# A change to a kernel

A Trainium2 kernel in raw Bass. Each change is traced through the code before it is run; then its result is given, and at the end why.

## The inputs

From the reference program:

~~~python
D_MODEL = 1024
BATCH = 1
SEQ = 256
DEPTH = 1
D_MIX = D_MODEL
ATTN_HEAD_DIM = 64
ATTN_HEADS = (D_MIX // 2) // ATTN_HEAD_DIM
ATTN_KV_HEADS = 2
ATTN_WIDTH = ATTN_HEADS * ATTN_HEAD_DIM
ATTN_KV_WIDTH = ATTN_KV_HEADS * ATTN_HEAD_DIM
WINDOW = 128
BLOCK = 128
ROPE_THETA = 10000.0
GLA_HEADS = 4
GLA_WIDTH = D_MIX - ATTN_WIDTH
GLA_DV = GLA_WIDTH // GLA_HEADS
GLA_DK = GLA_DV // 2
GLA_QK_WIDTH = GLA_HEADS * GLA_DK
GLA_GATE_RANK = 16
GLA_GATE_TAU = 16.0
GLA_CHUNK = 64
D_FF = 2816
PLE_DIM = 256
EPS = 1e-6
IN_SIZES = (ATTN_WIDTH, ATTN_KV_WIDTH, ATTN_KV_WIDTH,
            GLA_QK_WIDTH, GLA_QK_WIDTH, GLA_WIDTH, GLA_GATE_RANK, GLA_WIDTH)
D_IN = sum(IN_SIZES)
DEPTH_2 = 2
N_AB_LAYERS = (DEPTH_2 + 1) // 2
N_C_LAYERS = DEPTH_2 // 2
M_HEADS = 4
M_QK_DIM = 64
M_V_DIM = 128
M_CHUNK = 64
GATE_SOFTCAP = 15.0
G_HEADS = 4
G_K_DIM = 128
G_V_DIM = 128
G_CHUNK = 64
SHORT_CONV = 4
C_HEADS = 8
C_K_DIM = D_MODEL // C_HEADS
C_V_DIM = D_MODEL // C_HEADS
C_CHUNK = 32
def setup_inputs(seed=0):
    out = dict(first_inputs(seed))
    for name, value in second_inputs(seed + 1).items():
        if name != "x":
            out[name + "_2"] = value
    return out
def setup_inputs(seed=0):
    import zlib
    import numpy as np
    out = dict(_drawn_inputs(seed))
    spreads = {}
    factors = {'q_norm': 6.104,
     'k_norm': 5.215,
     'attn_sinks': 31.34,
     'ple_gate_norm': 3.801,
     'ffn_conv_b_2': 2.739}
    for name, (base, spread) in spreads.items():
        noise = np.random.default_rng([zlib.crc32(name.encode()), seed]).standard_normal(out[name].shape)
        drawn = base * np.exp(spread * noise) if base else spread * noise
        out[name] = __import__('jax').numpy.asarray(drawn.astype(out[name].dtype))
    for name, factor in factors.items():
        out[name] = (out[name] * factor).astype(out[name].dtype)
    return out
~~~

## The kernel

This version passes the check below. Parts that the changes do not touch are left out, as marked.

~~~python
from contextlib import ExitStack
import numpy as np
import concourse.bass as bass
from concourse import mybir
F32 = mybir.dt.float32
F32R = mybir.dt.float32r
U32 = mybir.dt.uint32
ALU = mybir.AluOpType
ACT = mybir.ActivationFunctionType
AX_X = mybir.AxisListType.X
P = 128
SEQ = 256
NT = SEQ // P
D = 1024
KC = D // P
F = 2816
FC = F // P
GROUP = 256
GROUPS = F // GROUP
BANK = 512
# ... lines 21 to 23 left out
EPS = 1e-6
# ... lines 25 to 30 left out
def shape_constants():
    j = np.arange(P)[:, None]
    i = np.arange(P)[None, :]
    parts = {"ident": (j == i), "upper": (j <= i)}
# ... lines 35 to 57 left out
    def did(self, engine, name):
        assert name not in self.made, name
        self.count[engine] = self.count.get(engine, 0) + 1
        self.made[name] = (f"{engine}_done", self.count[engine])
        return self.sem(f"{engine}_done"), 1
    def after(self, name):
        if self.numbered is None:
            return self.sem("pe_done"), 1
        s, n = self.numbered[name]
        return self.sem(s), n
def build(nc, A, out, numbered, stop=None):
    const_at, _ = shape_constants()
    ctx = ExitStack()
    with ctx:
        steps = Steps(nc, ctx, numbered)
        after = steps.after
# ... lines 74 to 80 left out
        xh = sb("xh", [P, KC, SEQ], F32R)
        xl = sb("xl", [P, KC, SEQ], F32R)
        hidh = sb("hidh", [P, 2, 2, SEQ], F32R)
        hidl = sb("hidl", [P, 2, 2, SEQ], F32R)
# ... lines 85 to 90 left out
        psum = ctx.enter_context(nc.psum_tensor("psum", [P, 8, BANK], F32))
        class Columns:
            def __init__(self, tile):
                self.tile, self.n = tile, 0
            def take(self, n, parts=P):
                a = self.tile[0:parts, self.n:self.n + n]
                self.n += n
                assert self.n <= self.tile.shape[1], self.n
                return a
        few = Columns(small)
        def bank(b, a=0, n=BANK):
            return psum[:, b, a:a + n]
# ... lines 103 to 108 left out
        nrm = arena[:, 11776:13824].rearrange("p (t d) -> p t d", t=NT)
        emb = arena[:, 0:2048].rearrange("p (t d) -> p t d", t=NT)
        sgm = arena[:, 2048:4096].rearrange("p (t d) -> p t d", t=NT)
# ... lines 112 to 114 left out
        lo_done = sem("lo_done")
        used = sem("used")
# ... lines 117 to 119 left out
        hid_lo = sem("hid_lo")
# ... lines 121 to 123 left out
        params = sem("params")
        x_in = [sem(f"x_in{t}") for t in range(NT)]
        ident_in = sem("ident_in")
# ... lines 127 to 140 stand in the diff
            gain_at[name] = (n, counts[n % 2])
        def pool_gain(pool, name):
            n, _ = gain_at[name]
            if n >= 2:
                pool.wait_ge(*after(GAINS[n - 2][2]))
            at = 0
            for v in GAINS[n][1]:
# ... lines 148 to 160 left out
        FFN = SWIGLU + CONVFF
        first_slot, total_slots = {}, 0
        for part, slots in PARTS:
            first_slot[part] = total_slots
            total_slots += slots
        def sp_slot(sp, s, i, shape, parts):
            if not (isinstance(i, int) and s + RING * i < RING):
                sp.wait_ge(lo_done, 2 * (s - RING) + 2 + 2 * RING * i)
# ... lines 169 to 173 left out
        def sp_gate_up(sp, s, i, n, g):
            wg, wu, _ = FFN[n]
# ... lines 176 to 204 left out
        def split_hi(act, p, shape=(4, 512), i=0):
# ... lines 206 to 209 left out
            r, hi, _ = piece_of(p, shape)
            nc.scalar.activation(hi, r, ACT.Copy).then_inc(hi_done, 1)
        def split_lo(dve, p, shape=(4, 512), i=0):
            dve.wait_ge(hi_done, p + 1 + 2 * RING * i)
            r, hi, lo = piece_of(p, shape)
            nc.vector.tensor_tensor(lo, r, hi.bitcast(F32), ALU.subtract).then_inc(lo_done, 1)
        def weights(p, a, b):
            return (whi[:, p % RING, 0:a * b].rearrange("p (a b) -> p a b", a=a),
                    wlo[:, p % RING, 0:a * b].rearrange("p (a b) -> p a b", a=a))
        def three(pe_out, sh, sl, mh, ml, start, stop):
            nc.tensor.matmul(pe_out, sh, mh, start=start, stop=False, skip_group_check=True)
            nc.tensor.matmul(pe_out, sh, ml, start=False, stop=False, skip_group_check=True)
            return nc.tensor.matmul(pe_out, sl, mh, start=False, stop=stop, skip_group_check=True)
        def pe_turn(pe, X, t, b, to, tile, ready):
            pe.wait_ge(*after(ready))
            for c in range(4):
                last = nc.tensor.transpose(bank(to, c * P, P), tile[:, t, b * BANK + c * P:b * BANK + c * P + P], ident)
            last.then_inc(*steps.did("pe", f"{X}.T{t}{b}"))
# ... lines 228 to 230 left out
        def act_turn(act, X, t, b, at):
            src, hi, _ = turned(t, b, at)
            act.wait_ge(*after(f"{X}.T{t}{b}"))
            nc.scalar.activation(hi, src, ACT.Copy).then_inc(*steps.did("act", f"{X}.xh{t}{b}"))
        def dve_turn(dve, X, t, b, at):
            src, hi, lo = turned(t, b, at)
            dve.wait_ge(*after(f"{X}.xh{t}{b}"))
            nc.vector.tensor_tensor(lo, src, hi.bitcast(F32), ALU.subtract).then_inc(*steps.did("dve", f"{X}.xl{t}{b}"))
        half_power = few.take(64)
        def pool_rstd(pool, name, total, n, count, scratch):
            nc.gpsimd.tensor_scalar(scratch, total, 1.0 / count, EPS, ALU.mult, ALU.add)\
                .then_inc(*steps.did("pool", f"{name}.mean"))
            pool.wait_ge(*after(f"{name}.mean"))
            nc.gpsimd.tensor_tensor(scratch, scratch, half_power[:, 0:n], ALU.pow)\
                .then_inc(*steps.did("pool", name))
        ADD = {"ffn0": 0.5, "mix0o": 1.0, "ffn1": 0.5}
        POST = {"abo": "abp", "ffn2": "ffn2p", "hgo": "hgp", "ffn3": "ffn3p"}
# ... lines 248 to 256 stand in the diff
        def product_ready(prev, t, b):
            if (t, b) == (1, 1):
# ... lines 259 to 326 stand in the diff
                nc.vector.tensor_tensor(cut(nrm, t, b), bank(2 * t + b), g[:, b * BANK:b * BANK + BANK], ALU.mult)\
                    .then_inc(*steps.did("dve", f"{prev}.p{t}{b}"))
# ... lines 329 to 404 stand in the diff
        def pe_piece(pe, p, hi, lo, start, i=0, tile=None):
            pe.wait_ge(lo_done, p + 1 + 2 * RING * i)
            wh, wl = weights(p, 1, D)
            for t, b in BANKS:
                if tile in (None, t):
                    tok, col = slice(t * P, t * P + P), slice(b * BANK, b * BANK + BANK)
# ... lines 411 to 428 stand in the diff
                wait_turned(pe, part, 0)
# ... lines 430 to 436 stand in the diff
        def pe_unit(pe, p, rows=(), columns=(), shape=(4, 512), which=(0, 1, 2, 3), tile=None):
            for k in which:
                pe.wait_ge(lo_done, p + k + 1)
                wh, wl = weights(p + k, shape[0] // 2, shape[1])
                for kk in range(2):
                    kc = 2 * k + kk
                    for c0, c1, outs, starts in rows:
                        for t in range(NT) if tile is None else (tile,):
                            tok = slice(t * P, t * P + P)
                            last = three(outs[t], xh[:, kc, tok], xl[:, kc, tok], wh[:, kk, c0:c1], wl[:, kk, c0:c1],
# ... lines 447 to 450 left out
                if tile != 0:
                    last.then_inc(used, 1)
# ... lines 453 to 455 left out
        def splits(split, eng, p, shape=(4, 512), which=(0, 1, 2, 3)):
            for k in which:
                split(eng, p + k, shape)
        def pe_gate_up(pe, n, g, q, p, i):
            if not isinstance(g, int) or n * GROUPS + g >= 2:
                pe.wait_ge(hid_lo, g + n * GROUPS - 1)
            for k in range(4):
                if isinstance(g, int) and g == 0 and k % 2 == 0:
                    wait_turned(pe, f"ffn{n}", k // 2)
                pe.wait_ge(lo_done, p + k + 1 + 2 * RING * i)
                wh, wl = weights(p + k, 2, 512)
                for kk in range(2):
                    kc = 2 * k + kk
                    for c in range(2):
                        for j in range(2):
                            col = slice(256 * j + 128 * c, 256 * j + 128 * c + 128)
# ... lines 472 to 474 left out
                last.then_inc(used, 1)
        def pe_down(pe, n, g, q, p, i):
            pe.wait_ge(hid_lo, g + n * GROUPS + 1)
            for c in range(2):
                pe_piece(pe, p + c, hidh[:, q, c, :], hidl[:, q, c, :], False, i)
        def pe_ffn(pe, n):
# ... lines 481 to 484 left out
            for b in range(4):
                nc.tensor.matmul(bank(b), zero_r[:, :], xh[:, 0:2, :], start=True, stop=True, skip_group_check=True)
            def body(i):
                for half in range(2):
                    q = p + 4 + 6 * half
                    pe_gate_up(pe, n, i * 2 + half + 1, (half + 1) % 2, q, i)
                    pe_down(pe, n, i * 2 + half, half, q + 4, i)
            ffn_loop(pe, body)
# ... lines 493 to 504 stand in the diff
            G0 = n * GROUPS
            first = isinstance(g, int) and g == 0
            act.wait_ge(used, p + 2 * RING * i - (0 if first else 2))
# ... lines 508 to 516 left out
            act.wait_ge(conv_all, g + (G0 - 2 * GROUPS) + 1)
# ... lines 518 to 520 left out
        def dve_hidden(dve, n, g, q, i):
# ... lines 522 to 527 left out
            dve.wait_ge(conv_mid, g + (G0 - 2 * GROUPS) + 1)
            for k, done in ((1, conv_one), (0, conv_all)):
                if k == 0:
                    dve.wait_ge(conv_one, g + (G0 - 2 * GROUPS) + 1)
# ... lines 532 to 549 left out
        def act_ffn(act, n, following):
            p = 2 * first_slot[f"ffn{n}"]
            def body(i):
                for half in range(2):
                    q, g = p + 4 + 6 * half, i * 2 + half
                    early = 4 if isinstance(g, int) and g == 0 else 2
# ... lines 556 to 575 left out
            tail_splits(13)
            act_hid_hi(act, n, g, 0, b + 16, 0)
# ... lines 578 to 584 stand in the diff
                for half in range(2):
                    q, g = p + 4 + 6 * half, i * 2 + half
                    early = 4 if isinstance(g, int) and g == 0 else 2
                    for k in range(early):
                        split_lo(dve, q + k, i=i)
                    dve_hidden(dve, n, g, half, i)
                    for k in range(early, 4):
# ... lines 592 to 607 left out
            tail_splits(13)
            dve_hid_lo(dve, n, g, 0)
# ... lines 610 to 616 stand in the diff
            if st in ("ple", "ab"):
                first_pieces(split, eng, st, (4, 5))
        def first_pieces(split, eng, st, which):
            for k in which if st in stages else ():
                if st in ("ple", "ab"):
                    first, shape = (2 * first_slot["emb"], (2, D)) if st == "ple" else (2 * first_slot["ab"], (8, 16))
                    split(eng, first + k, shape if k < 2 else (4, 512) if st == "ab" else (2, D))
                else:
                    split(eng, 2 * first_slot[st] + k)
# ... lines 626 to 692 left out
        def dve_a_sums(dve):
            sq = sqa.rearrange("p (t n) -> p t n", t=NT)
            ss = a_ss.rearrange("p (t k) -> p t k", t=NT)
# ... lines 696 to 698 left out
        def dve_a_rows(dve):
# ... lines 700 to 716 left out
            for name, n, out_, heads in (("k", kn, kr, 2), ("q", qn, qr, 8)):
# ... lines 718 to 721 left out
                lo, hi = slice(0, 32), slice(32, 64)
# ... lines 723 to 927 left out
        def dve_level_l(dve, X, n, half, q, k, e, l, ready=()):
# ... lines 929 to 1106 left out
        def dve_mix0(dve):
# ... lines 1108 to 1139 left out
            for t in range(NT):
                dve_turn(dve, "mix0o", t, 1, 6 + t)
            out_splits(split_lo, dve, "mix0o", (7,))
            first_pieces(split_lo, dve, "ffn1", (0, 1))
        def pe_turn_p(pe):
            for c in range(2):
                for t in range(NT):
                    last = nc.tensor.transpose(bank(6, c * 256 + t * P, P), p_rows[:, t, c * P:c * P + P], ident)
# ... lines 1148 to 1158 stand in the diff
            p = 2 * first_slot["emb"]
            for c in range(2):
                pe.wait_ge(lo_done, p + c + 1)
# ... lines 1162 to 1168 stand in the diff
            pe_out_last(pe, "ple")
        def made(t):
            return psum[:, 4 + 2 * t:6 + 2 * t, :]
        def act_ple(act):
            total = emb_sums[0]
            act.wait_ge(used, 2 * first_slot["ple"])
            for t in range(NT):
                nc.scalar.activation(rows(sgm[:, t, :]), made(t), ACT.Square, accum_out=total[:, t:t + 1])\
# ... lines 1177 to 1183 stand in the diff
            for t in range(NT):
                pool.wait_ge(*after(f"emb.ss{t}"))
                pool_rstd(pool, f"emb.r{t}", total[:, t:t + 1], 1, D, r[:, t:t + 1])
        def dve_ple(dve):
            _, r = emb_sums
            g = gain_of(dve, "emb")
            for t in range(NT):
                dve.wait_ge(*after(f"emb.r{t}"))
# ... lines 1192 to 1198 stand in the diff
        Y = {"dk": arena[:, 0:1024], "dq": arena[:, 1024:2048], "dv": arena[:, 2048:3072], "mqk": arena[:, 8192:9216]}
        krow, qrow, vb = arena[:, 3072:4096], arena[:, 4096:5120], arena[:, 5120:6144]
        kb, kbT, kT2, qT2 = arena[:, 6144:7168], arena[:, 7168:8192], arena[:, 0:1024], arena[:, 1024:2048]
# ... lines 1202 to 1223 left out
        def pe_conv_unit(pe, name, ready=()):
# ... lines 1225 to 1228 left out
        def act_conv_first(act, name):
            act.wait_ge(used, ab_p[name] + 4)
            b = conv_banks(name)
            for c in range(4):
                last = nc.scalar.activation(Y[name][:, c * 256:c * 256 + 256], bank(b[c // 2], (c % 2) * 256, 256), ACT.Identity,
                                            scale=conv_tap(name, 3, c))
            last.then_inc(*steps.did("act", f"{name}.c3"))
        def dve_conv_rest(dve, name):
            b = conv_banks(name)
            for k in (2, 1, 0):
                dve.wait_ge(*after(f"{name}.c{k + 1}"))
                lag = 3 - k
                for c in range(4):
                    y = Y[name][:, c * 256 + lag:c * 256 + 256]
                    last = nc.vector.scalar_tensor_tensor(y, bank(b[c // 2], (c % 2) * 256, 256 - lag), conv_tap(name, k, c), y,
                                                          ALU.mult, ALU.add)
                last.then_inc(*steps.did("dve", f"{name}.c{k}"))
        def act_conv_silu(act, name):
            act.wait_ge(*after(f"{name}.c0"))
# ... lines 1248 to 1254 stand in the diff
                        for kk in range(4):
                            kc = 4 * m + kk
                            tok = slice(t * P, t * P + P)
                            last = three(bank(7, t * 16, 16), xh[:, kc, tok], xl[:, kc, tok], wh[:, kk, :], wl[:, kk, :],
                                         start=(kc == 0 and t == 0), stop=(kc == KC - 1))
                        if t == 1:
                            last.then_inc(used, 1)
                pe_unit(pe, ab_p["mv"], rows=[(0, 512, [bank(0), bank(1)], (True, True))], which=(k,), tile=t)
            pe_between(pe, "ab", piece)
            pe_conv_unit(pe, "mqk")
        def dve_gates(dve):
            dve.wait_ge(used, ab_p["small"] + 2)
            z, src = by_t(gz), bank(7, 0, 32).rearrange("p (t n) -> p t n", t=NT)
            b = spread["ab_m_gate_bias_2"].unsqueeze(1).broadcast_to([P, NT, 8])
            nc.vector.tensor_tensor(z[:, :, 0:8], src[:, :, 0:8], b, ALU.add).then_inc(*steps.did("dve", "gate.if"))
            dt = spread["ab_g_dt_bias_2"].unsqueeze(1).broadcast_to([P, NT, 4])
            nc.vector.tensor_tensor(z[:, :, 8:12], src[:, :, 8:12], dt, ALU.add).then_inc(*steps.did("dve", "gate.a"))
            nc.vector.tensor_copy(z[:, :, 12:16], src[:, :, 12:16]).then_inc(*steps.did("dve", "gate.b"))
        def act_gates(act):
            act.wait_ge(*after("gate.b"))
            nc.scalar.activation(by_t(gth), by_t(gz)[:, :, 0:8], ACT.Tanh, scale=1.0 / 15.0).then_inc(*steps.did("act", "gate.th"))
# ... lines 1276 to 1279 left out
            nc.scalar.activation(e[:, :, 4:8], e[:, :, 4:8], ACT.Exp, scale=-1.0).then_inc(*steps.did("act", "gate.ea"))
            nc.scalar.activation(e[:, :, 0:4], by_t(gcap)[:, :, 4:8], ACT.Exp, scale=-1.0).then_inc(*steps.did("act", "gate.ef"))
# ... lines 1282 to 1768 left out
        h_at, h_cross = (arena[:, 9216:10240], hq[0]), arena[:, 10240:10752]
        h_sil = (arena[:, 10752:11776], hk[0])
# ... lines 1771 to 1777 stand in the diff
        H_BANK = {0: 0, 1: 4, 2: 2, 3: 6, 4: 2, 5: 6, 6: 6, 7: 2}
        LEVEL_BANK = (0, 4)
        O_BANK = (2, 6)
        LEVEL_ORDER = [8, 0, 1, 2, 3, 4, 5, 6, 7]
        LEAD = 2
        AFTER = [1, 1, 1, 2, 1, 2, 1, 1, 2, 1, 1, 1, 2, 1, 2, 2, 0, 0]
        H_STEPS = [(u, n) for u in range(2) for n in LEVEL_ORDER]
        def pieces_after(g):
            first = LEAD + sum(AFTER[:g])
# ... lines 1787 to 1789 left out
        def dve_bounds(dve):
            nc.vector.tensor_tensor(lb_d, lb_logits[:, 8:16], lb_logits[:, 0:8], ALU.subtract).then_inc(*steps.did("dve", "lb.d"))
        def act_bounds(act):
            act.wait_ge(*after("lb.d"))
            nc.scalar.activation(lb, lb_d, ACT.Sigmoid).then_inc(*steps.did("act", "lb.s"))
            nc.scalar.activation(rest, lb_d, ACT.Sigmoid, scale=-1.0).then_inc(*steps.did("act", "lb.rest"))
# ... lines 1796 to 1798 left out
        def act_h_forget(act, u):
            act.wait_ge(used, hu(HF[u]) + 4)
            f = wide2(H_BANK[HF[u]])
            nc.scalar.activation(hb[u], f, ACT.Sigmoid).then_inc(*steps.did("act", f"hf{u}.s"))
            nc.scalar.activation(hk[u], f, ACT.Sigmoid, scale=-1.0).then_inc(*steps.did("act", f"hf{u}.k"))
# ... lines 1804 to 1806 left out
            for x in range(4):
                t = slice(x * SEQ, x * SEQ + SEQ)
                col = slice(4 * u + x, 4 * u + x + 1)
# ... lines 1810 to 1892 left out
        def dve_h_exponents(dve, m):
            u, n = divmod(m, 8)
            ready = [f"hb{u}{x}" for x in range(4)] + ([f"h{(m - 2) // 8}.l{(m - 2) % 8}"] if m >= 2 else [])
            dve_level_x(dve, f"h{u}", n, ALL_LEVELS[n], hb[u], h_e[u][n % 2], ready)
        def dve_h_decayed(dve, m):
            u, n = divmod(m, 8)
            if m >= 2:
                v, k = divmod(m - 2, 8)
                ready = [f"h{v}.P{k}"]
            else:
                ready = []
# ... lines 1904 to 1917 left out
        def act_h_square(act, u):
            act.wait_ge(*after(f"h{u}.O"))
            b = O_BANK[u]
            nc.scalar.activation(by_t(h_sq[u]), psum[:, b:b + 2, :], ACT.Square).then_inc(*steps.did("act", f"ho{u}.sq"))
        def act_h_rstd(act, u):
            act.wait_ge(*after(f"ho{u}.ss"))
            nc.scalar.activation(h_r[u], h_ss[u], ACT.Ln, scale=1.0 / P, bias=eps_col).then_inc(*steps.did("act", f"ho{u}.lr"))
            act.wait_ge(*after(f"ho{u}.lr"))
            nc.scalar.activation(h_r[u], h_r[u], ACT.Exp, scale=-0.5).then_inc(*steps.did("act", f"ho{u}.r"))
        def dve_h_sums(dve, u):
            dve.wait_ge(*after(f"ho{u}.sq"))
            nc.vector.tensor_reduce(h_ss[u], h_sq[u].rearrange("p (k d) -> p k d", d=P), AX_X, ALU.add).then_inc(*steps.did("dve", f"ho{u}.ss"))
        def dve_h_out_gain(dve, u):
# ... lines 1931 to 1933 left out
            nc.vector.tensor_tensor(mix[:, :, 512 * u:512 * u + 512], psum[:, b:b + 2, :],
                                    g[:, 512 * u:512 * u + 512].unsqueeze(1).broadcast_to([P, NT, 512]), ALU.mult)\
                .then_inc(*steps.did("dve", "hg.last" if u else "ho0.g"))
        def dve_h_out_gate(dve, u, t):
            dve.wait_ge(*after("hg.last" if u else "ho0.g"))
# ... lines 1939 to 1942 left out
                last = nc.vector.scalar_tensor_tensor(m, m, h_r[u][:, 4 * t + x:4 * t + x + 1], tok_head(h_sil[u])(t, x),
                                                      ALU.mult, ALU.mult)
# ... lines 1945 to 1952 stand in the diff
                    pe.wait_ge(*after("hs1"))
                    for t in range(NT):
                        pe_turn(pe, "hgo", t, 0, 6 + t, mix, f"hgo.m0{t}")
# ... lines 1956 to 2084 left out
        def pool_params(pool):
# ... lines 2086 to 2102 left out
            for dst, src in loads:
                pool.dma_start(dst, src).then_inc(params, 16)
# ... lines 2105 to 2121 left out
                at += n
            last.then_inc(*steps.did("dve", "params"))
        STAGES = ["ffn0", "mix0", "ffn1", "ple", "ab", "ffn2", "hg", "ffn3"]
# ... lines 2125 to 2131 stand in the diff
        def _(sp):
            sp.dma_start(h[:, 0, :], A["x"][0, 0:P, :]).then_inc(x_in[0], 16)
            for st in stages:
                if st.startswith("ffn"):
                    sp_ffn(sp, int(st[3]))
                elif st == "mix0":
                    sp_mix0(sp)
                else:
                    for part in {"ple": ("emb", "ple"), "ab": ("ab", "abo"), "hg": ("hg", "hgo")}[st]:
# ... lines 2141 to 2143 left out
            for t, b in BANKS:
                sp.wait_ge(*after(f"{last}.h{t}{b}"))
                sp.dma_start(cut(o, t, b), cut(h, t, b)).then_inc(out_sem, 16)
            sp.wait_ge(out_sem, 64)
        @block.gpsimd
        def _(pool):
            nc.gpsimd.memset(half_power, -0.5).then_inc(*steps.did("pool", "half_power"))
            gains = iter([g[0] for g in GAINS])
            next_gain(pool, gains)
            pool.wait_ge(*after("half_power"))
            for prev, st in steps_of:
# ... lines 2155 to 2166 left out
                if st == "ple":
# ... lines 2168 to 2170 left out
                if st == "ab":
                    pool_ab(pool, gains)
                if st == "hg":
                    pool_hg(pool, gains)
# ... lines 2175 to 2180 stand in the diff
                if st and st.startswith("ffn"):
                    act_ffn(act, int(st[3]), following[st])
                if st == "mix0":
                    act_mix0(act)
                if st == "ple":
                    act_ple(act)
                if st == "ab":
                    act_ab(act)
                if st == "hg":
                    act_hg(act)
        @block.vector
        def _(dve):
            nc.vector.memset(zero_r[:, :].bitcast(F32), 0.0).then_inc(*steps.did("dve", "zero_r"))
            nc.vector.memset(ones, 1.0).then_inc(*steps.did("dve", "ones"))
            nc.vector.memset(eps_col, EPS).then_inc(*steps.did("dve", "eps_col"))
# ... lines 2196 to 2209 left out
        def _(pe):
# ... lines 2211 to 2224 left out
def kernel(**inputs):
# ... lines 2226 to 2231 left out
    def program(numbered):
        nc = _bacc.Bacc("TRN2", target_bir_lowering=False, num_devices=1)
        A = {name[3:]: nc.dram_tensor(name, a.shape, _mybir.dt.from_np(a.dtype), kind="ExternalInput").ap()
# ... lines 2235 to 2237 left out
    _, numbering = program(None)
    nc, _ = program(numbering)
    r = _run(nc, [arrays], core_ids=[0])
    return r.results[0]["out_0"]
~~~

## The check

Each version is built for the chip and then run in the instruction-level simulator with its race detector on. The run must end, and the outputs must be finite and agree with the reference within bounds. A version can fail by a data race, a semaphore race, a deadlock, NaN or inf, wrong values, a read of memory that it has not written, or a refusal by the build. The simulator fills memory that was never written with NaN and refuses most reads of bytes that still belong to an earlier tile.

## Change 1, to the kernel above

~~~diff
--- before.py
+++ after.py
@@ -127,14 +127,14 @@
         gains_in = [sem(f"gain_in{n}") for n in range(2)]
         out_sem = sem("stored")
         ng = A["norm_gains_2"]
-        GAINS = [("ffn0", [A["ffn1_norm"][0]], "ffn0.w11"), ("mix0", [A["mix_norm"][0]], "mix0.w11"),
-                 ("ffn1", [A["ffn2_norm"][0]], "ffn1.w11"), ("emb", [A["ple_norm"][0]], "emb.e1"),
-                 ("ple", [A["ple_gate_norm"][0]], "ple.w11"),
-                 ("ab", [ng[0, 0]], "ab.w11"), ("abh", [A["ab_m_norm_2"][0], A["ab_g_norm_2"][0]], "ab.last"),
+        GAINS = [("ffn0", [A["ffn1_norm"][0]], "ffn0.n11"), ("mix0", [A["mix_norm"][0]], "mix0.n11"),
+                 ("ffn1", [A["ffn2_norm"][0]], "ffn1.n11"), ("emb", [A["ple_norm"][0]], "emb.e1"),
+                 ("ple", [A["ple_gate_norm"][0]], "ple.n11"),
+                 ("ab", [ng[0, 0]], "ab.n11"), ("abh", [A["ab_m_norm_2"][0], A["ab_g_norm_2"][0]], "ab.last"),
                  ("abp", [ng[0, 1]], "abo.p11"),
-                 ("ffn2", [ng[0, 2]], "ffn2.w11"), ("ffn2p", [ng[0, 3]], "ffn2.p11"),
-                 ("hg", [ng[1, 0]], "hg.w11"), ("hgh", [A["c_norm_2"][0]], "hg.last"), ("hgp", [ng[1, 1]], "hgo.p11"),
-                 ("ffn3", [ng[1, 2]], "ffn3.w11"), ("ffn3p", [ng[1, 3]], "ffn3.p11")]
+                 ("ffn2", [ng[0, 2]], "ffn2.n11"), ("ffn2p", [ng[0, 3]], "ffn2.p11"),
+                 ("hg", [ng[1, 0]], "hg.n11"), ("hgh", [A["c_norm_2"][0]], "hg.last"), ("hgp", [ng[1, 1]], "hgo.p11"),
+                 ("ffn3", [ng[1, 2]], "ffn3.n11"), ("ffn3p", [ng[1, 3]], "ffn3.p11")]
         gain_at, counts = {}, [0, 0]
         for n, (name, parts, last_use) in enumerate(GAINS):
             counts[n % 2] += 16 * len(parts)
@@ -248,9 +248,10 @@
         TILE_FIRST = ("mix0", "ple", "ab")
         BANKS = [(t, b) for t in range(NT) for b in range(2)]
         sums = {}
+        eps_col, few_exp = few.take(1), few.take(1)
         def row_sums(X):
             if X not in sums:
-                sums[X] = (few.take(4), few.take(NT), few.take(NT))
+                sums[X] = (few.take(4), few.take(NT))
             return sums[X]
         def cut(tile, t, b):
             return tile[:, t, b * BANK:b * BANK + BANK]
@@ -259,68 +260,113 @@
                 return used, 2 * (first_slot[prev] + dict(PARTS)[prev])
             return after(f"{prev}.acc{t}{b}")
         def act_squares(act, src, total, t, b, done):
-            nc.scalar.activation(cut(nrm, t, b), src, ACT.Square, accum_out=total[:, 2 * t + b:2 * t + b + 1])\
+            nc.scalar.activation(cut(nrm, t, b), src, ACT.Square, scale=float(D) ** -0.5, accum_out=total[:, 2 * t + b:2 * t + b + 1])\
                 .then_inc(*steps.did("act", done))
         def act_between(act, prev, X):
+            post = prev in POST
             def product_squares(t, b):
-                if prev in POST:
-                    act.wait_ge(*product_ready(prev, t, b))
-                    act_squares(act, bank(2 * t + b), row_sums(prev)[0], t, b, f"{prev}.ps{t}{b}")
-            for t, b in BANKS[:3]:
-                product_squares(t, b)
-            if prev == "ple":
-                for t, b in BANKS:
-                    act.wait_ge(*product_ready(prev, t, b))
-                    nc.scalar.activation(cut(sgm, t, b), bank(2 * t + b), ACT.Sigmoid).then_inc(*steps.did("act", f"ple.g{t}{b}"))
-            if X is None:
+                act.wait_ge(*product_ready(prev, t, b))
+                act_squares(act, bank(2 * t + b), row_sums(prev)[0], t, b, f"{prev}.ps{t}{b}")
+            def gate(t, b):
+                act.wait_ge(*product_ready(prev, t, b))
+                nc.scalar.activation(cut(sgm, t, b), bank(2 * t + b), ACT.Sigmoid).then_inc(*steps.did("act", f"ple.g{t}{b}"))
+            def squares(t, b):
+                wait_h(act, prev, t, b)
+                act_squares(act, cut(h, t, b), row_sums(X)[0], t, b, f"{X}.ss{t}{b}")
+            def turn(t, b):
+                act_turn(act, X, t, b, 2 * t + b)
+            if prev not in ("x", "ple"):
+                nc.scalar.activation(few_exp, eps_col, ACT.Exp)
+            if post:
+                product_squares(0, 0)
+                product_squares(0, 1)
+                act_rstd(act, prev, "ps", 0)
+                if X:
+                    squares(0, 0)
+                    squares(0, 1)
+                    act_rstd(act, X, "ss", 0)
+                product_squares(1, 0)
                 product_squares(1, 1)
-                return
-            total, _, r = row_sums(X)
-            def squares(t):
-                for b in range(2):
-                    wait_h(act, prev, t, b)
-                    act_squares(act, cut(h, t, b), total, t, b, f"{X}.ss{t}{b}")
-            def scale(t, b):
-                act.wait_ge(*after(f"{X}.r{t}"))
-                act.wait_ge(*after(f"{X}.w{t}{b}"))
-                nc.scalar.activation(cut(nrm, t, b), cut(nrm, t, b), ACT.Identity, scale=r[:, t:t + 1])\
-                    .then_inc(*steps.did("act", f"{X}.n{t}{b}"))
-            product_squares(1, 1)
-            squares(0)
-            scale(0, 0)
-            scale(0, 1)
-            squares(1)
-            act_turn(act, X, 0, 0, 0)
-            act_turn(act, X, 0, 1, 1)
-            more_pieces(split_hi, act, X)
-            for b in range(2):
-                scale(1, b)
-            for b in range(2):
-                act_turn(act, X, 1, b, 2 + b)
+                act_rstd(act, prev, "ps", 1)
+                if X:
+                    turn(0, 0)
+                    turn(0, 1)
+                    squares(1, 0)
+                    squares(1, 1)
+                    act_rstd(act, X, "ss", 1)
+            elif X in TILE_FIRST:
+                if prev == "ple":
+                    gate(0, 0)
+                    gate(0, 1)
+                squares(0, 0)
+                squares(0, 1)
+                if prev != "ple":
+                    act_rstd(act, X, "ss", 0)
+                if prev == "ple":
+                    gate(1, 0)
+                first_pieces(split_hi, act, X, (2,))
+                if prev != "ple":
+                    squares(1, 0)
+                turn(0, 0)
+                if prev == "ple":
+                    gate(1, 1)
+                if X == "ple":
+                    act.wait_ge(used, 2 * first_slot["ple"])
+                turn(0, 1)
+                if prev == "ple":
+                    squares(1, 0)
+                first_pieces(split_hi, act, X, (3,))
+                squares(1, 1)
+                if prev != "ple":
+                    act_rstd(act, X, "ss", 1)
+                more_pieces(split_hi, act, X)
+            else:
+                squares(0, 0)
+                squares(0, 1)
+                act_rstd(act, X, "ss", 0)
+                squares(1, 0)
+                if prev == "x":
+                    squares(1, 1)
+                    act_rstd(act, X, "ss", 1)
+                turn(0, 0)
+                turn(0, 1)
+                if prev != "x":
+                    squares(1, 1)
+                    act_rstd(act, X, "ss", 1)
+            if X:
+                turn(1, 0)
+                turn(1, 1)
         def wait_h(eng, prev, t, b):
             if prev == "x":
                 if b == 0:
                     eng.wait_ge(x_in[t], 16)
             else:
                 eng.wait_ge(*after(f"{prev}.h{t}{b}"))
+        def act_rstd(act, part, ss, t):
+            total, r = row_sums(part)
+            m = r[:, t:t + 1]
+            act.wait_ge(*after(f"{part}.{ss}{t}0"))
+            nc.scalar.activation(m, total[:, 2 * t:2 * t + 1], ACT.Identity, bias=eps_col).then_inc(*steps.did("act", f"{part}.{ss}m{t}"))
+            act.wait_ge(*after(f"{part}.{ss}{t}1"))
+            act.wait_ge(*after(f"{part}.{ss}m{t}"))
+            nc.scalar.activation(m, total[:, 2 * t + 1:2 * t + 2], ACT.Ln, bias=m).then_inc(*steps.did("act", f"{part}.{ss}n{t}"))
+            act.wait_ge(*after(f"{part}.{ss}n{t}"))
+            nc.scalar.activation(m, m, ACT.Exp, scale=-0.5).then_inc(*steps.did("act", f"{part}.{ss}r{t}"))
         def pool_between(pool, prev, X):
-            for part, ss in ((prev, "ps"), (X, "ss")):
-                if (ss == "ps" and prev not in POST) or part is None:
-                    continue
-                total, mean, r = row_sums(part)
-                for t in range(NT):
-                    m = mean[:, t:t + 1]
-                    pool.wait_ge(*after(f"{part}.{ss}{t}0"))
-                    nc.gpsimd.tensor_scalar(m, total[:, 2 * t:2 * t + 1], 1.0 / D, EPS, ALU.mult, ALU.add)\
-                        .then_inc(*steps.did("pool", f"{part}.{ss}m{t}"))
-                    pool.wait_ge(*after(f"{part}.{ss}{t}1"))
-                    pool.wait_ge(*after(f"{part}.{ss}m{t}"))
-                    nc.gpsimd.tensor_scalar(m, total[:, 2 * t + 1:2 * t + 2], 1.0 / D, m, ALU.mult, ALU.add)\
-                        .then_inc(*steps.did("pool", f"{part}.{ss}n{t}"))
-                    pool.wait_ge(*after(f"{part}.{ss}n{t}"))
-                    nc.gpsimd.tensor_tensor(r[:, t:t + 1], m, half_power[:, 0:1], ALU.pow)\
-                        .then_inc(*steps.did("pool", f"{part}.{'pr' if ss == 'ps' else 'r'}{t}"))
+            if prev != "ple":
+                return
+            total, r = row_sums(X)
+            for t in range(NT):
+                m = r[:, t:t + 1]
+                pool.wait_ge(*after(f"{X}.ss{t}0"))
+                nc.gpsimd.tensor_scalar(m, total[:, 2 * t:2 * t + 1], EPS, None, ALU.add).then_inc(*steps.did("pool", f"{X}.ssm{t}"))
+                pool.wait_ge(*after(f"{X}.ss{t}1"))
+                pool.wait_ge(*after(f"{X}.ssm{t}"))
+                nc.gpsimd.tensor_tensor(m, m, total[:, 2 * t + 1:2 * t + 2], ALU.add).then_inc(*steps.did("pool", f"{X}.ssn{t}"))
+                pool.wait_ge(*after(f"{X}.ssn{t}"))
+                nc.gpsimd.tensor_tensor(m, m, half_power[:, 0:1], ALU.pow).then_inc(*steps.did("pool", f"{X}.ssr{t}"))
         def dve_between(dve, prev, X):
+            post = prev in POST
             def product_gain(t, b):
                 g = gain_of(dve, POST[prev])
                 dve.wait_ge(*after(f"{prev}.ps{t}{b}"))
@@ -329,76 +375,102 @@
             def gated(t, b):
                 dve.wait_ge(*after(f"ple.g{t}{b}"))
                 nc.vector.tensor_tensor(cut(sgm, t, b), cut(sgm, t, b), cut(emb, t, b), ALU.mult).then_inc(*steps.did("dve", f"ple.m{t}{b}"))
-            def prepare(t):
-                for b in range(2):
-                    if prev in POST:
-                        product_gain(t, b)
-                    if prev == "ple":
-                        gated(t, b)
-            def add(t):
-                for b in range(2):
-                    hh = cut(h, t, b)
-                    if prev in ADD:
-                        dve.wait_ge(*product_ready(prev, t, b))
-                        last = nc.vector.scalar_tensor_tensor(hh, bank(2 * t + b), ADD[prev], hh, ALU.mult, ALU.add)
-                    elif prev in POST:
-                        dve.wait_ge(*after(f"{prev}.pr{t}"))
-                        dve.wait_ge(*after(f"{prev}.p{t}{b}"))
-                        last = nc.vector.scalar_tensor_tensor(hh, cut(nrm, t, b), row_sums(prev)[2][:, t:t + 1], hh, ALU.mult, ALU.add)
-                    elif prev == "ple":
-                        dve.wait_ge(*after(f"ple.m{t}{b}"))
-                        last = nc.vector.tensor_tensor(hh, hh, cut(sgm, t, b), ALU.add)
-                    else:
-                        continue
-                    last.then_inc(*steps.did("dve", f"{prev}.h{t}{b}"))
-            def gained(t, b):
+            def add(t, b):
+                hh = cut(h, t, b)
+                if prev in ADD:
+                    dve.wait_ge(*product_ready(prev, t, b))
+                    last = nc.vector.scalar_tensor_tensor(hh, bank(2 * t + b), ADD[prev], hh, ALU.mult, ALU.add)
+                elif post:
+                    dve.wait_ge(*after(f"{prev}.psr{t}"))
+                    dve.wait_ge(*after(f"{prev}.p{t}{b}"))
+                    last = nc.vector.scalar_tensor_tensor(hh, cut(nrm, t, b), row_sums(prev)[1][:, t:t + 1], hh, ALU.mult, ALU.add)
+                else:
+                    gated(t, b)
+                    dve.wait_ge(*after(f"ple.m{t}{b}"))
+                    last = nc.vector.tensor_tensor(hh, hh, cut(sgm, t, b), ALU.add)
+                last.then_inc(*steps.did("dve", f"{prev}.h{t}{b}"))
+            def normed(t, b):
                 g = gain_of(dve, X)
-                dve.wait_ge(*after(f"{X}.ss{t}{b}"))
-                nc.vector.tensor_tensor(cut(nrm, t, b), cut(h, t, b), g[:, b * BANK:b * BANK + BANK], ALU.mult)\
-                    .then_inc(*steps.did("dve", f"{X}.w{t}{b}"))
-            prepare(0)
-            add(0)
-            if X is None:
-                prepare(1)
-                add(1)
+                dve.wait_ge(*after(f"{X}.ssr{t}"))
+                nc.vector.scalar_tensor_tensor(cut(nrm, t, b), cut(h, t, b), row_sums(X)[1][:, t:t + 1],
+                                               g[:, b * BANK:b * BANK + BANK], ALU.mult, ALU.mult)\
+                    .then_inc(*steps.did("dve", f"{X}.n{t}{b}"))
+            def turn(t, b):
+                dve_turn(dve, X, t, b, 2 * t + b)
+            if post:
+                product_gain(0, 0)
+                product_gain(0, 1)
+                add(0, 0)
+                add(0, 1)
+                if X:
+                    normed(0, 0)
+                    normed(0, 1)
+                product_gain(1, 0)
+                add(1, 0)
+                product_gain(1, 1)
+                add(1, 1)
+                if X:
+                    turn(0, 0)
+            elif X in TILE_FIRST:
+                add(0, 0)
+                add(0, 1)
+                normed(0, 0)
+                normed(0, 1)
+                add(1, 0)
+                first_pieces(split_lo, dve, X, (2,))
+                turn(0, 0)
+                add(1, 1)
+                turn(0, 1)
+                normed(1, 0)
+                normed(1, 1)
+                first_pieces(split_lo, dve, X, (3,))
+                more_pieces(split_lo, dve, X)
+                turn(1, 0)
+                turn(1, 1)
                 return
-            if prev == "x":
-                gained(0, 0)
-                gained(0, 1)
-                gained(1, 0)
-                gained(1, 1)
+            elif prev == "x":
+                normed(0, 0)
+                normed(0, 1)
+                normed(1, 0)
+                normed(1, 1)
                 for t, b in BANKS:
-                    dve_turn(dve, X, t, b, 2 * t + b)
+                    turn(t, b)
                 return
-            if prev in POST or prev == "ple":
-                prepare(1)
-            gained(0, 0)
-            gained(0, 1)
-            add(1)
-            if X in TILE_FIRST:
-                dve_turn(dve, X, 0, 0, 0)
-                dve_turn(dve, X, 0, 1, 1)
-            gained(1, 0)
-            gained(1, 1)
-            if X not in TILE_FIRST:
-                dve_turn(dve, X, 0, 0, 0)
-                dve_turn(dve, X, 0, 1, 1)
-            more_pieces(split_lo, dve, X)
-            dve_turn(dve, X, 1, 0, 2)
-            dve_turn(dve, X, 1, 1, 3)
-        def pe_between(pe, X, piece=None):
+            else:
+                add(0, 0)
+                add(0, 1)
+                normed(0, 0)
+                normed(0, 1)
+                add(1, 0)
+                add(1, 1)
+                turn(0, 0)
+            if X:
+                normed(1, 0)
+                normed(1, 1)
+                turn(1, 0)
+                turn(0, 1)
+                turn(1, 1)
+        EARLY_TURN = {"ffn0": 2, "mix0o": 2, "ffn1": 2, "ple": 3}
+        def pe_turn_first(pe, X):
             for b in range(2):
                 pe_turn(pe, X, 0, b, b, nrm, f"{X}.n0{b}")
+        def pe_between(pe, X, piece=None):
+            prev = dict((st, p) for p, st in steps_of)[X]
+            if prev not in EARLY_TURN:
+                pe_turn_first(pe, X)
             if piece:
+                pe.wait_ge(*after(f"{X}.xl00"))
+                piece(0, 0)
+                piece(0, 1)
                 pe.wait_ge(*after(f"{X}.xl01"))
-                for k in range(3):
-                    piece(0, k)
+                piece(0, 2)
             for b in range(2):
                 pe_turn(pe, X, 1, b, 2 + b, nrm, f"{X}.n1{b}")
             if piece:
                 piece(0, 3)
-                wait_turned(pe, X, 1)
                 for k in range(4):
+                    if k % 2 == 0:
+                        wait_turned(pe, X, k // 2)
                     piece(1, k)
         def wait_turned(pe, X, b):
             pe.wait_ge(*after(f"{X}.xl1{b}"))
@@ -411,18 +483,30 @@
                     last = three(bank(2 * t + b), hi[:, tok], lo[:, tok], wh[:, 0, col], wl[:, 0, col], start=start, stop=False)
             if tile != 0:
                 last.then_inc(used, 1)
-        def pe_last_pieces(pe, X, p, parts, start=False):
-            for t, b in BANKS:
+        def pe_last_pieces(pe, X, p, parts, split=(), ready={}):
+            following = dict(steps_of).get(X)
+            early = EARLY_TURN.get(X) if following else None
+            rest = [n for n in range(len(parts)) if n not in split]
+            order = [(0, b, n) for b in range(2) for n in split]
+            order += [(0, b, n) for b in range(2) for n in rest]
+            order += [(1, b, n) for b in range(2) for n in range(len(parts))]
+            waited = set()
+            for t, b, n in order:
+                if n not in waited:
+                    waited.add(n)
+                    if n in ready:
+                        pe.wait_ge(*ready[n])
+                    pe.wait_ge(lo_done, p + n + 1)
+                if (t, b, n) == (1, 1, early):
+                    pe_turn_first(pe, following)
+                hi, lo = parts[n]
                 tok, col = slice(t * P, t * P + P), slice(b * BANK, b * BANK + BANK)
-                for n, (hi, lo) in enumerate(parts):
-                    if (t, b) == (0, 0):
-                        pe.wait_ge(lo_done, p + n + 1)
-                    wh, wl = weights(p + n, 1, D)
-                    last = three(bank(2 * t + b), hi[:, tok], lo[:, tok], wh[:, 0, col], wl[:, 0, col],
-                                 start=(start and n == 0), stop=(n == len(parts) - 1))
-                    if (t, b) == (1, 1):
-                        last.then_inc(used, 1)
-                if (t, b) != (1, 1):
+                wh, wl = weights(p + n, 1, D)
+                last = three(bank(2 * t + b), hi[:, tok], lo[:, tok], wh[:, 0, col], wl[:, 0, col],
+                             start=False, stop=(n == len(parts) - 1))
+                if (t, b) == (1, 1):
+                    last.then_inc(used, 1)
+                elif n == len(parts) - 1:
                     last.then_inc(*steps.did("pe", f"{X}.acc{t}{b}"))
         def pe_out(pe, part, k, tile=None):
             if k == 0 and tile is None:
@@ -430,7 +514,7 @@
             pe_piece(pe, 2 * first_slot[part] + k, xh[:, k, :], xl[:, k, :], k == 0, tile=tile)
         def pe_out_last(pe, part):
             wait_turned(pe, part, 1)
-            first = 6 if part == "ple" else 4
+            first = 4
             for k in range(4, first):
                 pe_out(pe, part, k)
             pe_last_pieces(pe, part, 2 * first_slot[part] + first, [(xh[:, k, :], xl[:, k, :]) for k in range(first, 8)])
@@ -493,12 +577,12 @@
             b = tail_at(p)
             for m in range(2):
                 pe_gate_up(pe, n, GROUPS - 2 + m, 1 - m, b + 4 * m, 0)
-            for m in range(2):
-                pe_down(pe, n, GROUPS - 3 + m, m, b + 8 + 2 * m, 0)
+            pe_down(pe, n, GROUPS - 3, 0, b + 8, 0)
+            pe.wait_ge(hid_lo, n * GROUPS + GROUPS - 1)
             if n == 1:
                 pe_turn_p(pe)
-            pe.wait_ge(hid_lo, n * GROUPS + GROUPS)
-            pe_last_pieces(pe, X, b + 12, [(hidh[:, 0, c, :], hidl[:, 0, c, :]) for c in range(2)])
+            pe_last_pieces(pe, X, b + 10, [(hidh[:, q, c, :], hidl[:, q, c, :]) for q in (1, 0) for c in range(2)],
+                           split=(0, 1), ready={2: (hid_lo, n * GROUPS + GROUPS)})
         def tail_at(p):
             return p + 4 + 6 * (GROUPS - 3)
         def act_hidden(act, n, g, q, p, i):
@@ -578,7 +662,6 @@
             first_pieces(split_hi, act, following, (0, 1))
             if n == 1:
                 act_turn_p(act)
-            first_pieces(split_hi, act, following, (2,) if n == 2 else (2, 3))
         def dve_ffn(dve, n, following):
             p = 2 * first_slot[f"ffn{n}"]
             def body(i):
@@ -610,7 +693,6 @@
             first_pieces(split_lo, dve, following, (0, 1))
             if n == 1:
                 dve_turn_p(dve)
-            first_pieces(split_lo, dve, following, (2,) if n == 2 else (2, 3))
         def rows(a):
             return a.rearrange("p (b n) -> p b n", b=2)
         def more_pieces(split, eng, st):
@@ -1148,11 +1230,11 @@
             last.then_inc(*steps.did("pe", "emb.T"))
         def act_turn_p(act):
             act.wait_ge(*after("emb.T"))
-            act.wait_ge(used, 2 * (first_slot["emb"] - 1))
-            nc.scalar.activation(hidh[:, 1], bank(6).rearrange("p (c t) -> p c t", c=2), ACT.Copy).then_inc(*steps.did("act", "emb.xh"))
+            act.wait_ge(used, tail_at(2 * first_slot["ffn1"]) + 8)
+            nc.scalar.activation(xh[:, 4:6, :], bank(6).rearrange("p (c t) -> p c t", c=2), ACT.Copy).then_inc(*steps.did("act", "emb.xh"))
         def dve_turn_p(dve):
             dve.wait_ge(*after("emb.xh"))
-            nc.vector.tensor_tensor(hidl[:, 1], bank(6).rearrange("p (c t) -> p c t", c=2), hidh[:, 1].bitcast(F32), ALU.subtract)\
+            nc.vector.tensor_tensor(xl[:, 4:6, :], bank(6).rearrange("p (c t) -> p c t", c=2), xh[:, 4:6, :].bitcast(F32), ALU.subtract)\
                 .then_inc(*steps.did("dve", "emb.xl"))
         def pe_ple(pe):
             pe.wait_ge(*after("emb.xl"))
@@ -1162,7 +1244,7 @@
                 wh, wl = weights(p + c, 1, D)
                 for t, b in BANKS:
                     tok, col = slice(t * P, t * P + P), slice(b * BANK, b * BANK + BANK)
-                    last = three(bank(4 + 2 * t + b), hidh[:, 1, c, tok], hidl[:, 1, c, tok], wh[:, 0, col], wl[:, 0, col],
+                    last = three(bank(4 + 2 * t + b), xh[:, 4 + c, tok], xl[:, 4 + c, tok], wh[:, 0, col], wl[:, 0, col],
                                  start=(c == 0), stop=(c == 1))
                 last.then_inc(used, 1)
             pe_between(pe, "ple", lambda t, k: pe_out(pe, "ple", k, tile=t))
@@ -1177,7 +1259,7 @@
                     .then_inc(*steps.did("act", f"emb.ss{t}"))
             out_splits(split_hi, act, "ple", range(4, 8))
             act.wait_ge(*after("emb.ss1"))
-            first_pieces(split_hi, act, "ab", (0, 1, 2, 3))
+            first_pieces(split_hi, act, "ab", (0, 1))
         emb_sums = few.take(NT), few.take(NT)
         def pool_ple(pool):
             total, r = emb_sums
@@ -1192,7 +1274,7 @@
                 nc.vector.scalar_tensor_tensor(rows(emb[:, t, :]), made(t), r[:, t:t + 1], rows(g), ALU.mult, ALU.mult)\
                     .then_inc(*steps.did("dve", f"emb.e{t}"))
             out_splits(split_lo, dve, "ple", (4, 5, 6, 7))
-            first_pieces(split_lo, dve, "ab", (0, 1, 2, 3))
+            first_pieces(split_lo, dve, "ab", (0, 1))
         ab_p = {"small": 2 * first_slot["ab"]}
         for n, name in enumerate(("mv", "mqk", "dk", "dq", "dv", "mo", "dg")):
             ab_p[name] = ab_p["small"] + 2 + 4 * n
@@ -1248,7 +1330,7 @@
             nc.scalar.activation(Y[name], Y[name], ACT.Silu).then_inc(*steps.did("act", f"{name}.y"))
         def pe_ab_first(pe):
             def piece(t, k):
-                if k == 0:
+                if k == (0 if t else 2):
                     for m in range(2):
                         pe.wait_ge(lo_done, ab_p["small"] + m + 1)
                         wh, wl = weights(ab_p["small"] + m, 4, 16)
@@ -1771,7 +1853,6 @@
         h_sq = (hk[0], arena[:, 6144:7168])
         lb_d, lb, rest = (few.take(8) for _ in range(3))
         h_ss, h_r = (few.take(8), few.take(8)), (few.take(8), few.take(8))
-        eps_col = few.take(1)
         wide2 = lambda b: psum[:, b:b + 2, :].rearrange("p b n -> p (b n)")
         hu = lambda n: piece_at("hg", n)
         HF, HQ, HV, HG = (0, 2), (1, 3), (4, 7), (5, 6)
@@ -1945,8 +2026,9 @@
             last.then_inc(*steps.did("dve", f"hgo.m{u}{t}"))
         def pe_hg(pe):
             pe_between(pe, "hg")
-            wait_turned(pe, "hg", 1)
             for p in range(hu(0), hu(2) + LEAD):
+                if p in (hu(0), hu(0) + 2):
+                    wait_turned(pe, "hg", (p - hu(0)) // 2)
                 pe_h_piece(pe, p)
             for g in range(len(H_STEPS)):
                 if g == 16:
@@ -2125,7 +2207,7 @@
         stages = STAGES[:STAGES.index(stop) + 1] if stop else STAGES
         ENDS = dict(zip(STAGES, ["ffn0", "mix0o", "ffn1", "ple", "abo", "ffn2", "hgo", "ffn3"]))
         steps_of = list(zip(["x"] + [ENDS[st] for st in stages], stages + [None]))
-        LATE = {"x": (0, 1, 2, 3), "mix0o": (2, 3), "abo": (2, 3), "ffn2": (3,), "hgo": (2, 3)}
+        LATE = {"x": (0, 1, 2, 3), "mix0o": (2, 3), "abo": (2, 3), "ffn2": (2, 3), "hgo": (2, 3)}
         following = dict(zip(stages, stages[1:] + [None]))
         block = ctx.enter_context(nc.Block())
         @block.sync
@@ -2175,6 +2257,7 @@
         @block.scalar
         def _(act):
             act_loads(act)
+            act.wait_ge(*after("eps_col"))
             for prev, st in steps_of:
                 act_between(act, prev, st)
                 first_pieces(split_hi, act, st, LATE.get(prev, ()))
~~~

### Trace

1. Hunks in order.
   - GAINS: last-use names go from `w11` to `n11`.
   - `eps_col` moves up, `few_exp` is new, and `row_sums` gives (4, NT) columns.
   - `act_squares` gains a scale. `act_between`, `pool_between` and `dve_between` are rewritten around `act_rstd`, touching nrm, h, sgm and banks 0-3.
   - `EARLY_TURN` and `pe_turn_first` are new. `pe_between` waits `xl00`, runs two pieces, then waits `xl01`.
   - `pe_last_pieces` gets an order list. `pe_out_last` has `first = 4`.
   - The `pe_ffn` tail folds the down product of group 9 into the last pieces.
   - emb's transposed rows move from hidh/hidl[:,1] to xh/xl[:,4:6].
   - Splits (2,3) move out of the ffn tails and `act_ple`. The small `ab` unit moves to k=2 for tile 0. `pe_hg` waits per half. `LATE["ffn2"]` is (2,3). ACT first waits `eps_col`.

2. Arithmetic of the new rstd. Squares carry `scale=float(D) ** -0.5`, so each accumulator holds sum/1024. Identity with `bias=eps_col` gives ss0+EPS, Ln with `bias=m` gives ln(ss0+ss1+EPS), and Exp with scale -0.5 gives the power -1/2. Each of the three waits on the step before it, as a same-engine read after write requires. The pool branch for `ple` adds EPS, adds the second half, then takes the power. Values agree.

3. Who writes `eps_col` before its first reader? The vector block's memset has a `did("eps_col")`, and ACT executes `act.wait_ge(*after("eps_col"))` before the first `act_between`. `few_exp` is only written. The columns taken per part drop from 8 to 6, so the space shrinks.

4. Gain names. Every X issues `normed(1,1)` last among its `normed` calls, so `{X}.n11` follows all reads of that gain. With a POST part, DVE alternates gains n and n+1, which lie in the two different slots. Gain n+2 waits for n's last use. This closes.

5. Ring arithmetic in the ffn tail. One loop trip covers two groups of 6 pieces and advances by `2 * RING`, so RING = 6. With b = `tail_at`: gate/up b..b+7, group 8 down b+8 and b+9, group 9 down b+10 and b+11, group 10 down b+12 and b+13, next stage from b+14.
   - Splits b+14 and b+15 reuse b+8 and b+9, which `pe_down(pe, n, GROUPS - 3, 0, b + 8, 0)` releases.
   - b+16 and b+17 reuse b+10 and b+11, whose `used` comes at (1,1,0) and (1,1,1).
   - The early turn for ffn0 and ffn1 stands at (1,1,2), after both. It waits `n00` and `n01`, which need acc00 and acc01, and these come earlier in `order`. No cycle here.
   - The split waits themselves (lines 206-209) are left out, so this holds for any wait of the natural form `used >= p - 5`.

6. Order list with four parts: (0,0,0),(0,0,1),(0,1,0),(0,1,1), then (0,0,2),(0,0,3),(0,1,2),(0,1,3), then (1,0,0..3) and (1,1,0..3). acc00 fires at n=3 of (0,0), so all four products are in. q runs 1 then 0: group 9 sits in q=1 and group 10 in q=0. `ready={2: ...}` holds group 10 for `hid_lo` = n*11+11. Sums are complete.

7. Early transposes overwrite banks 0 and 1. Are their readers finished? `add(0,0)` and `add(0,1)` read them on DVE before `normed`, and `pe_turn` waits `n0b`. For `ple` the ACT gates precede `h0b`, which precedes `n0b`. Safe.

8. emb in xh[:,4:6]. `act_turn_p` waits `used >= tail_at(...) + 8`, so all gate/up reads of xh have ended. `act_turn` (0,1) of ple writes xh[:,4:8, 0:128]. ACT waits `used, 2 * first_slot["ple"]` just before it, after both emb pieces. DVE's xl half follows through `ple.xh01`. The buffer reuse is ordered.

9. ple to ab, possible cycle. ACT: gates (0,0),(0,1), squares, gate(1,0), split 2, turn(0,0), gate(1,1), turn(0,1). PE's turn stands at (1,1,3), with `used` for ple pieces 4 to 6 before it, and split A+2 needs only piece 4. gate(1,1) needs the final `used`, after the turn, which needs only n00 and n01. DVE's `add(1,1)` waits g11, issued after xh00. It progresses.

10. `pe_between` with a piece, X = "ple". PE's new code is:
   `pe.wait_ge(*after(f"{X}.xl00"))`, `piece(0, 0)`, `piece(0, 1)`, and only then `pe.wait_ge(*after(f"{X}.xl01"))`.
   Operands: k=0 and k=1 read xh[:,0:2] of tile 0, inside the half that xl00 covers. The inputs are ready. What about the output?

11. The ple piece is `lambda t, k: pe_out(pe, "ple", k, tile=t)`. That reaches `pe_piece`, where `for t, b in BANKS: if tile in (None, t)` selects (0,0) and (0,1) for tile 0, and `three(bank(2 * t + b), ...)` writes bank 0 and bank 1, with start=True for k=0.
   Bank 1 holds `ple.T01`: `pe_turn(pe, X, 0, b, b, ...)` uses `to = b`, and both `turn(0, 1)` helpers pass `2 * t + b` = 1. Bank 1 is therefore still the source of ACT's copy to xh[:,4:8] and of DVE's subtraction to xl[:,4:8].

12. Does another wait order them? `pe_out` waits only if `tile is None`. `pe_piece` waits `lo_done, p + 1` for piece index 2, and DVE issues `first_pieces(split_lo, dve, X, (2,))` before `turn(0, 0)`, so that count is met with xl00.
   On DVE the order is split 2, turn(0,0), `add(1,1)`, turn(0,1). xl00 is therefore signalled before DVE reads bank 1. On ACT, `turn(0, 1)` comes after `turn(0, 0)` and may still be pending or running when xl00 fires. `used >= 2*first_slot["ple"]` was produced by PE before this point and does not hold PE back.
   Nothing in the printed lines makes PE's first bank 1 matmul wait for either reader. The old code waited `xl01` before any piece.

13. The Trainium skill's PSUM page says two engines on one bank and quadrant at once raise a collision, and that the guard must be by bank. Here it is also a plain write after read: the product could replace T01 before it is copied.

14. Does `ab` share it? Its piece writes `outs[t]` = bank(0) for tile 0, and T00 was read by xl00. The small unit is at k=2, behind xl01, and uses bank 7. ab is safe. The mix0 piece stands in omitted lines, so it stays undecided.

15. `pe_hg` waits half 0 before pieces hu(0), hu(0)+1 and half 1 before hu(0)+2. Its first pieces write H_BANK[0] = 0 and the bank beside it, already covered by xl10 at DVE's place: order xl10, xl01, xl11. Much of the code that uses HG's banks beyond that is left out. The POST branch on ACT, turn(0,0), turn(0,1), squares(1,b), matches DVE, where add(1,b) precedes turn(0,0). No cycle is seen.

16. Weighing. The arithmetic, gains, ring and stage crossings hold. In the ple stage, PE starts the tile 0 product into bank 1 after xl00 alone, while ACT and DVE reads of T01 in that bank are unordered with it. The missing order exists on every schedule, so the race detector should report it before wrong numbers matter. The forecast is a data race on PSUM bank 1.

Verdict before the run: it fails with a data race (chance of passing: 5 in 100).

### Result

The version failed with a data race.

~~~text
PsumBankConflict: PSUM bank conflict (core 0): Activation READ(psum) and the earlier PE WRITE(psum) both use PSUM bank 1, partitions 0-31, and nothing orders them: the earlier instruction is PE instruction #3351 and engine Activation is only synchronized with PE instructions through #3345.
Prior Instruction I-7748 :  PE Matmult out=[dt.float32@psum_set+512:[[4096, 128], [1, 512]]] in=[dt.float32r@whi_set+512:[[6144, 128], [1, 512]], dt.float32r@xl_set:[[2048, 128], [1, 128]]] start_tensor_calc=False stop_tensor_calc=False tile_size=(128, 128) tile_position=(0, 0) 
Current Instruction I-1549 : ACT Activation wait:S[pe_done]>=50 out=[dt.float32r@xh_set+1024:[[2048, 128], [256, 4], [1, 128]]] in=[dt.float32@psum_set+512:[[4096, 128], [1, 512]], 0, 1, 0] func=ActivationFunctionType.Copy  update:S[act_done]++1
~~~

## Trying a fix

Steps 10 to 12 found this fault: PE #3351 writes bank 1 in `piece(0, 0)` of `ple`, unordered with ACT's `turn(0, 1)`, synchronized only through #3345. A repair must order each bank. Tile 1 of `ple` repeats it in bank 3; `ab`'s small unit reads `xl11`'s half early; `hg` likely overwrites bank 1 before `xl01`.

~~~diff
--- before.py
+++ after.py
@@ -475,9 +475,11 @@
         def wait_turned(pe, X, b):
             pe.wait_ge(*after(f"{X}.xl1{b}"))
-        def pe_piece(pe, p, hi, lo, start, i=0, tile=None):
+        def pe_piece(pe, p, hi, lo, start, i=0, tile=None, second=None):
             pe.wait_ge(lo_done, p + 1 + 2 * RING * i)
             wh, wl = weights(p, 1, D)
             for t, b in BANKS:
                 if tile in (None, t):
+                    if b == 1 and second is not None:
+                        pe.wait_ge(*second)
                     tok, col = slice(t * P, t * P + P), slice(b * BANK, b * BANK + BANK)
                     last = three(bank(2 * t + b), hi[:, tok], lo[:, tok], wh[:, 0, col], wl[:, 0, col], start=start, stop=False)
@@ -512,5 +514,6 @@
             if k == 0 and tile is None:
                 wait_turned(pe, part, 0)
-            pe_piece(pe, 2 * first_slot[part] + k, xh[:, k, :], xl[:, k, :], k == 0, tile=tile)
+            second = after(f"{part}.xl{tile}1") if k == 0 and tile is not None else None
+            pe_piece(pe, 2 * first_slot[part] + k, xh[:, k, :], xl[:, k, :], k == 0, tile=tile, second=second)
         def pe_out_last(pe, part):
             wait_turned(pe, part, 1)
@@ -1333,4 +1336,6 @@
                 if k == (0 if t else 2):
                     for m in range(2):
+                        if t == 1:
+                            wait_turned(pe, "ab", m)
                         pe.wait_ge(lo_done, ab_p["small"] + m + 1)
                         wh, wl = weights(ab_p["small"] + m, 4, 16)
@@ -2027,4 +2032,5 @@
         def pe_hg(pe):
             pe_between(pe, "hg")
+            pe.wait_ge(*after("hg.xl01"))
             for p in range(hu(0), hu(2) + LEAD):
                 if p in (hu(0), hu(0) + 2):
~~~

PE now waits for `ple.xl01` before bank 1 and `ple.xl11` before bank 3; DVE's subtraction itself follows ACT's copy, so both readers are covered. The `ab` small unit waits per half, and its place, hence the `used` order, stays. None of the awaited turns needs a product behind its wait, so no cycle arises. The remaining risk is a fault in a later stage that this stop hid, especially around left-out lines. Chance of passing: 77 in 100.

The patched version passed the check.

It was not run on a chip. For `ple` the wait before bank 1 cures the reported fault and the wait before bank 3 cures the same fault in tile 1, while the bank 0 product of `piece(0, 0)` keeps its early start. It gives up the early start of the bank 1 product of `piece(0, 0)`, which change 1 had placed ahead of the wait for `xl01`: it now comes after that signal, because PE waits for it inside `piece(0, 0)`. The `ab` and `hg` hunks were not tested alone, and the `hg` one rests on the left-out `pe_h_piece`.

## Why change 1 failed

The deciding rule, which the Trainium skill's PSUM page shares with the message, is that accesses of two engines to one bank and quadrant must be ordered. Before the change, the wait for `xl01` ahead of any piece protected these lines. By that page a collision on the chip raises an error and mostly gives wrong read data; a matmul landing before the copy would also replace `T01`, so a chip can be harmed (not run).

The trace in hindsight. The forecast was right, by the reported cause; steps 11 and 12 decided it.

Step 14, "ab is safe", is false. At t=1, k=0 the small unit reads chunks 0 to 7 of tile 1 after `xl10` alone, which covers chunks 0 to 3. The patched version adds `wait_turned(pe, "ab", m)` there.

Step 15, "already covered by xl10", is false. By its own order `xl01` follows `xl10`, while `wide2(0)` spans banks 0 and 1. A race is likely, as `pe_h_piece` is left out; the patched version waits for `hg.xl01` first.

Step 16, "stage crossings hold", falls with these. The trace also missed ple's `piece(1, 0)`, which writes bank 3 after `xl10` alone. The failing run reported none of these three. Step 5 rested on left-out split waits, and the patched version passes with that part as it was.

To carry over. When a wait is split so that a consumer starts on the first half of its operand, list every bank the first product writes and every chunk it reads. Each bank needs a wait on a signal that comes after the last read of its old contents, and each chunk needs one on a signal that comes after its last write. One signal may serve for several of them.
